# A change to a kernel

A Trainium2 kernel in Tile. Each change is traced through the code before it is run; then its result is given, and at the end why.

## The inputs

From the reference program:

~~~python
D_MODEL = 2048
BATCH = 1
SEQ = 512
DEPTH = 1
N_HEADS = 8
N_KV_HEADS = 2
HEAD_DIM = 128
ATTN_WIDTH = N_HEADS * HEAD_DIM
KV_WIDTH = N_KV_HEADS * HEAD_DIM
Q_BLOCK = 128
ROPE_THETA = 10000.0
ROPE_PAIRS = HEAD_DIM // 4
GRID_W = 64
LRU_WIDTH = D_MODEL // 2
LRU_BLOCKS = 8
LRU_BW = LRU_WIDTH // LRU_BLOCKS
LRU_C = 8.0
CONV_W = 4
CONV_PAD = (2, 1)
MIX_WIDTH = ATTN_WIDTH + LRU_WIDTH
IN_WIDTH = ATTN_WIDTH + 2 * KV_WIDTH + ATTN_WIDTH + 2 * LRU_WIDTH
SPLITS = (ATTN_WIDTH,
          ATTN_WIDTH + KV_WIDTH,
          ATTN_WIDTH + 2 * KV_WIDTH,
          2 * ATTN_WIDTH + 2 * KV_WIDTH,
          2 * ATTN_WIDTH + 2 * KV_WIDTH + LRU_WIDTH)
EPS = 1e-6
kernel_name = "hymba_griffin_axialrope_hybrid_block"
_drawn_inputs = setup_inputs
def setup_inputs(seed: int = 0) -> dict:
    key = jax.random.key(seed)
    ks = jax.random.split(key, 16)
    f32 = jnp.float32
    x = jax.random.normal(ks[0], (BATCH, SEQ, D_MODEL), f32)
    norm_w = 1.0 + 0.02 * jax.random.normal(ks[1], (D_MODEL,), f32)
    w_in = jax.random.normal(ks[2], (D_MODEL, IN_WIDTH), f32) * D_MODEL ** -0.5
    q_norm_w = 1.0 + 0.02 * jax.random.normal(ks[3], (HEAD_DIM,), f32)
    k_norm_w = 1.0 + 0.02 * jax.random.normal(ks[4], (HEAD_DIM,), f32)
    conv_w = jax.random.normal(ks[5], (CONV_W, 1, LRU_WIDTH), f32) * CONV_W ** -0.5
    conv_b = 0.01 * jax.random.normal(ks[6], (LRU_WIDTH,), f32)
    lru_wa = jax.random.normal(ks[7], (2, LRU_BLOCKS, LRU_BW, LRU_BW), f32) * LRU_BW ** -0.5
    lru_ba = 0.01 * jax.random.normal(ks[8], (2, LRU_WIDTH), f32)
    lru_wx = jax.random.normal(ks[9], (2, LRU_BLOCKS, LRU_BW, LRU_BW), f32) * LRU_BW ** -0.5
    lru_bx = 0.01 * jax.random.normal(ks[10], (2, LRU_WIDTH), f32)
    u = jax.random.uniform(ks[11], (2, LRU_WIDTH), f32, minval=0.9, maxval=0.999)
    a0 = u ** (1.0 / LRU_C)
    lru_lambda = jnp.log(a0) - jnp.log1p(-a0)
    attn_norm_w = 1.0 + 0.02 * jax.random.normal(ks[12], (ATTN_WIDTH,), f32)
    lru_norm_w = 1.0 + 0.02 * jax.random.normal(ks[13], (LRU_WIDTH,), f32)
    w_out = jax.random.normal(ks[14], (MIX_WIDTH, D_MODEL), f32) * MIX_WIDTH ** -0.5
    return {"x": x, "norm_w": norm_w, "w_in": w_in, "q_norm_w": q_norm_w, "k_norm_w": k_norm_w,
            "conv_w": conv_w, "conv_b": conv_b, "lru_wa": lru_wa, "lru_ba": lru_ba,
            "lru_wx": lru_wx, "lru_bx": lru_bx, "lru_lambda": lru_lambda,
            "attn_norm_w": attn_norm_w, "lru_norm_w": lru_norm_w, "w_out": w_out}
def setup_inputs(seed=0):
    import zlib
    import numpy as np
    out = dict(_drawn_inputs(seed))
    spreads = {}
    factors = {'norm_w': 3.044,
     'q_norm_w': 7.885,
     'k_norm_w': 7.817,
     'lru_ba': 54.462,
     'lru_bx': 42.226,
     'attn_norm_w': 31.492,
     'lru_norm_w': 29.702,
     'conv_b': 3.218}
    for name, (base, spread) in spreads.items():
        noise = np.random.default_rng([zlib.crc32(name.encode()), seed]).standard_normal(out[name].shape)
        drawn = base * np.exp(spread * noise) if base else spread * noise
        out[name] = __import__('jax').numpy.asarray(drawn.astype(out[name].dtype))
    for name, factor in factors.items():
        out[name] = (out[name] * factor).astype(out[name].dtype)
    return out
~~~

## The kernel

This version passes the check below. Parts that the changes do not touch are left out, as marked.

~~~python
import itertools
from contextlib import ExitStack
import numpy as np
import concourse.bass as bass
import concourse.tile as tile
from concourse import mybir
from concourse._compat import with_exitstack
from concourse.masks import make_identity
F32 = mybir.dt.float32
F32R = mybir.dt.float32r
AF = mybir.ActivationFunctionType
ALU = mybir.AluOpType
AX = mybir.AxisListType
P = 128
SEQ = 512
DM = 2048
KT = DM // P
NT = SEQ // P
HD = 128
NH = 8
NKV = 2
G = NH // NKV
NB = 8
EPS = 1e-6
GRID_W = 64
ROPE_PAIRS = HD // 4
ROPE_THETA = 10000.0
LRU_K2, LRU_B4 = 12, 9
ATT_K2, ATT_B4, ATT_PT = 9, 4, 2
AHEAD = 600
WARM, WARM2 = 10, 4
STEPS = 1, 3
SOON = 40
H = 256
C_Q, C_K, C_GA, C_XR, C_GL = 0, 1024, 1536, 2560, 3584
R_CW, R_CB, R_BA, R_BX, R_LAM, R_AN, R_LN, R_END = 0, 32, 40, 56, 72, 88, 96, 104
@with_exitstack
def hybrid_kernel(
    ctx: ExitStack,
    tc: tile.TileContext,
    x: bass.AP,
    norm_w: bass.AP,
    w_in: bass.AP,
    q_norm_w: bass.AP,
    k_norm_w: bass.AP,
# ... lines 46 to 53 left out
    lru_norm_w: bass.AP,
    w_out: bass.AP,
    rope: bass.AP,
    out: bass.AP,
):
    nc = tc.nc
    xf = x.rearrange("b s d -> (b s) d")
    of = out.rearrange("b s d -> (b s) d")
    pools, order = {}, {"left": [], "right": []}
    def opened(name, side):
        pools[name] = tc.alloc_tile_pool(name=name, bufs=1, side=side, reuse_waits="tile")
        order[side].append(name)
        return pools[name]
    def closed(*names):
        for name in names:
            for side in order.values():
                if side and side[-1] == name:
                    side.pop()
                    pools.pop(name).release()
    cp = opened("cp", "left")
    opened("wr", "left")
    opened("xw", "left")
    opened("end", "right").tile([P, 120], F32, tag="end", name="end")
    hring = opened("hq", "right").ring(8 * 2048, name="hring")
    aring = pools["hq"].ring(8 * 2048, name="aring")
    opened("lru", "right")
    ps = ctx.enter_context(tc.tile_pool(name="ps", bufs=4, space=bass.MemoryType.PSUM))
    dp = ctx.enter_context(tc.tile_pool(name="dp", bufs=1, space=bass.MemoryType.DRAM))
    cnt = [0]
    def nm(s):
        cnt[0] += 1
        return f"{s}_{cnt[0]}"
    def x2():
        return pools["xw"].tile([P, SEQ], F32R, tag="x2", bufs=32, name=nm("x2"))
    def work():
        return ("lru", LRU_K2, LRU_B4) if "lru" in pools else ("att", ATT_K2, ATT_B4)
    def k2(dt=F32, shape=(P, SEQ)):
        pool, n, _ = work()
        return pools[pool].tile(list(shape), dt, tag="k2", bufs=n, name=nm("k2"))
    def b4(dt=F32, shape=(P, 2, SEQ)):
        pool, _, n = work()
        return pools[pool].tile(list(shape), dt, tag="b4", bufs=n, name=nm("b4"))
    def ev():
        for pool, n in (("lru", 4), ("qkv", 8), ("fin", 4)):
            if pool in pools:
                return pools[pool].tile([P, SEQ], F32, tag="ev", bufs=n, name=nm("ev"))
    def pj():
        return ps.tile([P, SEQ], F32, tag="pj", name=nm("pj"))
    def mm():
        return ps.tile([P, SEQ], F32, tag="mm", name=nm("mm"))
    def const(shape, name, dt=F32):
        return cp.tile(list(shape), dt, tag=name, name=name)
    def f(ap):
        return ap.bitcast(F32)
    def mm3(acc, lh, ll, rh, rl, start, stop):
        nc.tensor.matmul(acc, lh, rh, start=start, stop=False)
        nc.tensor.matmul(acc, lh, rl, start=False, stop=False)
        nc.tensor.matmul(acc, ll, rh, start=False, stop=stop)
    ident = const([P, P], "ident")
    ones = const([P, P], "ones")
    nc.vector.memset(ones, 1.0)
    make_identity(nc, ident)
    nhalf = const([P, 48], "nhalf")
    nc.gpsimd.memset(nhalf, -0.5)
    nw_st = const([KT, P], "nw_st")
    vec_st = const([R_END, P], "vec_st")
    def vec_load():
        for lo, src in (
            (R_CW, conv_w.rearrange("t o (n p) -> (t o n) p", p=P)),
            (R_CB, conv_b.rearrange("(n p) -> n p", p=P)),
            (R_BA, lru_ba.rearrange("d (n p) -> (d n) p", p=P)),
            (R_BX, lru_bx.rearrange("d (n p) -> (d n) p", p=P)),
            (R_LAM, lru_lambda.rearrange("d (n p) -> (d n) p", p=P)),
            (R_AN, attn_norm_w.rearrange("(n p) -> n p", p=P)),
            (R_LN, lru_norm_w.rearrange("(n p) -> n p", p=P)),
        ):
            nc.sync.dma_start(vec_st[lo : lo + src.shape[0], :], src)
    nw = const([P, KT], "nw")
    vec = const([P, R_END], "vec")
    def columns(dst, src):
        n = src.shape[0]
        pt = mm()
        nc.tensor.transpose(pt[:, :n], src, ident[:n, :n])
        with tc.high_priority():
            nc.vector.tensor_copy(dst, pt[:, :n])
    def v1(r):
        return vec[:, r : r + 1]
    def wraw(w, r0, c0, queues=(nc.sync,)):
        raw = pools["wr"].tile([P, 2, SEQ], F32, tag="wr", bufs=3, name=nm("wr"))
        src = w[r0 : r0 + 2 * P, c0 : c0 + SEQ].rearrange("(k p) e -> p k e", p=P)
        nk = len(queues)
        for k, queue in enumerate(queues):
            ks = slice(k * 2 // nk, (k + 1) * 2 // nk)
            queue.dma_start(raw[:, ks, :], src[:, ks, :])
            yield raw
    def wraw_first(w, r0, c0, queue):
        raw = pools["wr"].tile([P, 2, SEQ], F32, tag="wr", bufs=3, name=nm("wr"))
        for k, lo, hi in ((0, 0, H), (0, H, SEQ), (1, 0, SEQ)):
            queue.dma_start(raw[:, k, lo:hi], w[r0 + k * P : r0 + (k + 1) * P, c0 + lo : c0 + hi])
            if hi == SEQ:
                yield raw
    turn_of = [0]
    def wsplit(raw, k, rounded=nc.scalar.copy, parts=1):
        turn_of[0] += k
        pool = pools["wx" if "wx" in pools and turn_of[0] % 2 else "xw"]
        hi = pool.tile([P, SEQ], F32R, tag="wh", bufs=4, name=nm("wh"))
        lo = pool.tile([P, SEQ], F32R, tag="wl", bufs=4, name=nm("wl"))
        cols = [slice(n * SEQ // parts, (n + 1) * SEQ // parts) for n in range(parts)]
        for c in cols:
            rounded(hi[:, c], raw[:, k, c])
        for c in cols:
            nc.vector.tensor_sub(lo[:, c], raw[:, k, c], f(hi[:, c]))
        return hi, lo
    def wload(w, r0, c0):
        with tc.high_priority(AHEAD):
            (raw,) = wraw(w, r0, c0)
            return [wsplit(raw, k) for k in range(2)]
    xh, xl = [None] * KT, [None] * KT
    ssq = const([P, NT, KT // 2], "ssq")
    def xload(c, queues=(nc.sync,)):
        xc = b4(shape=(P, NT, 2 * P))
        nk = len(queues)
        for k, queue in enumerate(queues):
            ks = slice(k * 2 * P // nk, (k + 1) * 2 * P // nk)
            cs = slice(c * 2 * P + ks.start, c * 2 * P + ks.stop)
            queue.dma_start(xc[:, :, ks], xf[:, cs].rearrange("(t p) d -> p t d", p=P))
            yield xc
    def xturn(xc, kk, parts=1):
        xh[kk], xl[kk] = x2(), x2()
        n = NT // parts
        for h in range(parts):
# ... lines 185 to 192 left out
            )
    def turned_x(xc, kk, parts=1):
        for rest in list(xturn(xc, kk, parts)):
            rest()
    def xsquare(xc, c):
        for t in range(NT):
            nc.vector.scalar_tensor_tensor(
                xc[:, t, :], xc[:, t, :], 1.0, xc[:, t, :], op0=ALU.mult, op1=ALU.mult,
                accum_out=ssq[:, t, c : c + 1],
            )
    def xchunk(c):
        with tc.high_priority(AHEAD):
            (xc,) = xload(c)
        yield
        with tc.high_priority(AHEAD):
            for k in range(2):
                turned_x(xc, 2 * c + k)
        xsquare(xc, c)
        yield
    def rsqrt_mean(dst, src, n, width):
        nc.gpsimd.tensor_scalar(dst, src, 1.0 / n, EPS, op0=ALU.mult, op1=ALU.add)
        nc.gpsimd.tensor_tensor(dst, dst, nhalf[:, :width], op=ALU.pow)
    rstd = const([P, NT], "rstd")
    rbc = const([P, SEQ], "rbc")
    line_sb = const([NT, P], "line_sb")
    def rows(dst, col):
        pt = mm()
        nc.tensor.transpose(pt[:NT, :P], col, ident)
        nc.vector.tensor_copy(line_sb, pt[:NT, :P])
        line = dp.tile([1, SEQ], F32, tag=nm("line"), bufs=1, name=nm("line"))
        nc.gpsimd.dma_start(line.rearrange("o (t p) -> (o t) p", p=P), line_sb)
        nc.gpsimd.dma_start(dst, line.broadcast_to([P, SEQ]))
    def xstats():
        s = const([P, NT], "xsum")
        nc.vector.reduce_sum(s, ssq, axis=AX.X)
        rsqrt_mean(rstd, s, DM, NT)
        yield
        rows(rbc, rstd)
    def proj_feat(c0, acc, first=None, given={}):
        acc += [pj() for _ in range(4)]
        for c in range(KT // 2):
            if c == 0 and first:
                for k, (wh, wl) in enumerate(first):
                    for j, (w, x_) in enumerate(((wh, xh), (wl, xh), (wh, xl))):
                        for e in range(4):
                            nc.tensor.matmul(
                                acc[e], w[:, e * P : (e + 1) * P], x_[k],
                                start=k == 0 and j == 0, stop=False,
                            )
                            if (j, e) in ((1, 1), (2, 3)):
                                yield c, 2 * k + j - 1
                        if (k, j) == (0, 0):
                            yield None
                continue
            ws = given[c] if c in given else wload(w_in, c * 2 * P, c0)
            for e in range(4):
                es = slice(e * P, (e + 1) * P)
                for k, (wh, wl) in enumerate(ws):
                    kk = 2 * c + k
                    mm3(acc[e], wh[:, es], wl[:, es], xh[kk], xl[kk], kk == 0, kk == KT - 1)
                yield c, e
    def tok_block(acc, w, r0, c0, lh, ll, nk):
        acc += [pj() for _ in range(NT)]
        for c in range(nk // 2):
            ws = wload(w, r0 + c * 2 * P, c0)
            for t in range(NT):
                ts_ = slice(t * P, (t + 1) * P)
                for k, (wh, wl) in enumerate(ws):
                    kk = 2 * c + k
                    mm3(acc[t], lh[kk][:, ts_], ll[kk][:, ts_], wh, wl, kk == 0, kk == nk - 1)
                yield c, t
    def proj_tok(c0, acc):
        yield from tok_block(acc, w_in, 0, c0, xh, xl, KT)
    def weave(fill, chain):
        for n in chain:
            for _ in range(n):
                next(fill, None)
    def drain(fill):
        for _ in fill:
            pass
    c1 = const([P, 2 * NB], "c1")
    c2 = const([P, 2 * NB], "c2")
    def lru_consts():
        lam = vec[:, R_LAM : R_LAM + 2 * NB]
        w = 2 * NB
        a, y, s, s2, acc = (const([P, w], f"lc{j}") for j in range(5))
        nc.vector.tensor_scalar(a, lam, -1.0, None, op0=ALU.mult)
        nc.vector.tensor_tensor(a, a, lam, op=ALU.max)
        nc.scalar.activation(y, a, AF.Exp, scale=-1.0)
        nc.vector.tensor_scalar(s, y, 2.0, None, op0=ALU.add)
        nc.vector.reciprocal(s, s)
        nc.vector.tensor_mul(s, s, y)
        nc.vector.tensor_mul(s2, s, s)
        nc.vector.tensor_scalar(acc, s2, 1.0 / 17, 1.0 / 15, op0=ALU.mult, op1=ALU.add)
        for j in (13, 11, 9, 7, 5, 3, 1):
            nc.vector.tensor_mul(acc, acc, s2)
            nc.vector.tensor_scalar(acc, acc, 1.0 / j, None, op0=ALU.add)
        nc.vector.tensor_mul(acc, acc, s)
        nc.vector.tensor_scalar(a, lam, -1.0, 0.0, op0=ALU.mult, op1=ALU.max)
        nc.vector.scalar_tensor_tensor(a, acc, 2.0, a, op0=ALU.mult, op1=ALU.add)
        nc.vector.tensor_scalar(c1, a, -8.0, None, op0=ALU.mult)
        nc.vector.tensor_scalar(c2, a, -4.0, None, op0=ALU.mult)
    hp, ap_ = [None] * (NB // 2), [None] * (NH // 2)
    sums = {}
    def evac_bc(acc):
        res = []
        with tc.high_priority():
            for a in acc:
                e = ev()
                nc.vector.tensor_mul(e, a, rbc)
                res.append(e)
        return res
    gate_maps = {}
    def gate_loads(half):
        for n in range(4 * half, 4 * half + 4):
            gr = k2(shape=(P, 4, P))
            with tc.high_priority(AHEAD):
                nc.sync.dma_start(gr[:, 0:2, :], lru_wa[:, n].rearrange("d c e -> c d e"))
                nc.sync.dma_start(gr[:, 2:4, :], lru_wx[:, n].rearrange("d c e -> c d e"))
            yield gr
    def lru_half(half, acc):
        grs = gate_maps.pop(half, None) or list(gate_loads(half))
        xrs = evac_bc(acc)
        for b in range(0, 4, 2):
            bs = slice(b, b + 2)
            steps = ((6, 4, 8, 4), (10, 5, 8, 5))[half][bs]
            yield from lru_pair(4 * half + b, xrs[bs], grs[bs], steps, 99 if half and b else 0)
    def lru_pair(n0, xrs, grs, steps, rest):
# ... lines 321 to 370 left out
        for b, n in enumerate((n0, n0 + 1)):
# ... lines 372 to 379 left out
            if b == 0:
                hp[n // 2] = hring.tile([P, 2, SEQ], F32, name=nm("hs"))
            nc.vector.tensor_add(hp[n // 2][:, b, :], i[:, 0, :], i[:, 1, :])
    def lru_squares():
        hsum = pools["rot"].tile([P, 2, SEQ], F32, tag="hsum", name="hsum")
        nc.scalar.activation(hsum, hp[0], AF.Square)
        for pair in hp[1:]:
            yield 2
            sq = pools["rot"].tile([P, 2, SEQ], F32, tag="hsq", bufs=1, name=nm("hsq"))
            nc.scalar.activation(sq, pair, AF.Square)
            nc.vector.tensor_add(hsum, hsum, sq)
        nc.vector.tensor_add(hsum[:, 0, :], hsum[:, 0, :], hsum[:, 1, :])
        sums["l"] = [hsum[:, 0, :]]
    def rope_consts():
        rq, rk = (pools["rope"].tile([P, NT, 2, HD], F32, name=n, tag=n) for n in ("rq", "rk"))
        for dst, src, sc in ((rk, k_norm_w, 1.0), (rq, q_norm_w, HD**-0.5)):
# ... lines 396 to 407 left out
    def evac_tok(acc, tile_of):
        res = []
        with tc.high_priority():
            for t in range(NT):
                e = tile_of()
                nc.scalar.activation(e, acc[t], AF.Identity, scale=rstd[:, t : t + 1])
                res.append(e)
        return res
    def norm_rope(es, nh, tab):
        es = [e[:, : nh * HD].rearrange("p (h d) -> p h d", d=HD) for e in es]
        rs = []
        for e in es:
            r = pools["rot"].tile([P, nh], F32, tag=f"rr{nh}", bufs=NT, name=nm("rr"))
            for h in range(nh):
                sq = pools["rot"].tile([P, HD], F32, tag="sh", bufs=1, name=nm("sh"))
                nc.scalar.activation(sq, e[:, h, :], AF.Square, accum_out=r[:, h : h + 1])
            rsqrt_mean(r, r, HD, nh)
            rs.append(r)
        for t, (e, r) in enumerate(zip(es, rs)):
            sq = pools["rot"].tile([P, nh, HD], F32, tag="sq", bufs=2, name=nm("sq"))
            nc.vector.tensor_mul(e, e, r[:, :, None].broadcast_to([P, nh, HD]))
            for s in range(2):
                nc.vector.tensor_mul(
                    sq.rearrange("p h (a s d) -> p h a s d", s=2, d=32)[:, :, :, s, :],
                    e.rearrange("p h (a s d) -> p h a s d", s=2, d=32)[:, :, :, 1 - s, :],
                    tab[:, t, 1, :].rearrange("p (a s d) -> p a s d", s=2, d=32)[:, None, :, s, :]
                    .broadcast_to([P, nh, 2, 32]),
                )
            nc.vector.tensor_mul(e, e, tab[:, t, 0, :][:, None, :].broadcast_to([P, nh, HD]))
            nc.vector.tensor_add(e, e, sq)
        return es
    kth, ktl = [None] * NKV, [None] * NKV
    vh = [None] * NT
    vl = [None] * NT
    def turn(rot, h):
        pt = mm()
        for t in range(NT):
            nc.tensor.transpose(pt[:, t * P : (t + 1) * P], rot[t][:, h, :], ident)
        return pt
    def split_ps(pt, hi, lo):
        nc.scalar.copy(hi, pt)
        nc.vector.tensor_sub(lo, pt, f(hi))
    def kv(es):
        rot = norm_rope(es, NKV, rk)
        yield 20
        opened("wx", "right")
        for t in range(NT):
            vv = es[t][:, NKV * HD :]
            vt = pools["qkv"].tile([P, 2, NKV * HD], F32R, tag="v", bufs=NT, name=nm("v"))
            vh[t], vl[t] = vt[:, 0, :], vt[:, 1, :]
            nc.scalar.copy(vh[t], vv)
            nc.vector.tensor_sub(vl[t], vv, f(vh[t]))
        yield from lru_squares()
        for h in range(NKV):
            yield (16, 4)[h]
            kt = pools["qkv"].tile([P, 2, SEQ], F32R, tag="kt", bufs=NKV, name=nm("kt"))
            kth[h], ktl[h] = kt[:, 0, :], kt[:, 1, :]
            split_ps(turn(rot, h), kth[h], ktl[h])
        r = group_rstd(sums["l"], "r_l", NB * P)
        yield 4
        rows(gbc, r)
    def turned(rot, h):
        q = b4(F32R)
        soon(split_ps, turn(rot, h), q[:, 0, :], q[:, 1, :])
        return q[:, 0, :], q[:, 1, :]
    def weights(q, g, t):
        qh, ql = q
        tt = slice(t * P, (t + 1) * P)
        sc = mm()
        mm3(sc, qh[:, tt], ql[:, tt], kth[g], ktl[g], True, True)
        return soon(softmax, sc)
    def soon(what, *given):
        with tc.high_priority(SOON):
            return what(*given)
    def softmax(sc):
        mx = pools["att"].tile([P, 1], F32, tag="mx", bufs=16, name=nm("mx"))
        nc.vector.tensor_reduce(mx, sc, axis=AX.X, op=ALU.max, negate=True)
        p = k2()
        sm = pools["att"].tile([P, 1], F32, tag="sm", bufs=16, name=nm("sm"))
        nc.scalar.activation(p, sc, AF.Exp, bias=mx, accum_out=sm)
        nc.vector.reciprocal(sm, sm)
        nc.gpsimd.tensor_scalar(p, p, sm, 0.0, op0=ALU.mult, op1=ALU.add)
        return p
    def turn_weights(p, t, pth, ptl):
        tt = slice(t * P, (t + 1) * P)
        pt = mm()
        for s in range(NT):
            nc.tensor.transpose(pt[:, s * P : (s + 1) * P], p[:, s * P : (s + 1) * P], ident)
        p3 = pt.rearrange("p (s q) -> p s q", q=P)
        soon(split_ps, p3, pth[:, :, tt], ptl[:, :, tt])
    def values(h, pth, ptl):
        gs = slice(h // G * HD, (h // G + 1) * HD)
        o = mm()
        for s in range(NT):
            mm3(o, vh[s][:, gs], vl[s][:, gs], pth[:, s, :], ptl[:, s, :], s == 0, s == NT - 1)
        if h % 2 == 0:
            ap_[h // 2] = aring.tile([P, 2, SEQ], F32, name=nm("av"))
        av, asum = ap_[h // 2][:, h % 2, :], sums["a"]
        nc.vector.tensor_copy(av, o)
        if h == 0:
            nc.scalar.activation(asum, av, AF.Square)
        else:
            sq = k2()
            nc.scalar.activation(sq, av, AF.Square)
            nc.gpsimd.tensor_add(asum, asum, sq)
    def attention(rots):
        qs, ps_, pts = {h: turned(rots[0], h) for h in range(2)}, {}, {}
        yield 13
        for d in range(2 * NH + 3):
            h, half = divmod(d - 4, 2)
            if h >= 0 and half == 0:
                values(h, *pts.pop(h))
            h, half = divmod(d - 2, 2)
            if 0 <= h < NH:
                if half == 0:
                    pts[h] = [
                        pools["att"].tile([P, NT, SEQ], F32R, tag="pt", bufs=ATT_PT, name=nm("pt"))
                        for _ in range(2)
                    ]
                for t in (2 * half, 2 * half + 1):
                    turn_weights(ps_.pop((h, t)), t, *pts[h])
            h, half = divmod(d, 2)
            if h < NH:
                if half == 1 and h + 2 < NH:
                    qs[h + 2] = turned(rots[(h + 2) // G], (h + 2) % G)
                for e, t in enumerate((2 * half, 2 * half + 1)):
                    ps_[h, t] = weights(qs[h], h // G, t)
                    yield STEPS[e]
            elif d < 2 * NH + 2:
                yield sum(STEPS)
            else:
                yield 0
    def gate(gs, pairs, row, sig):
        for e, g in enumerate(gs):
            if e == 0 or sig is not k2:
                ss = [sig() for _ in gs] if sig is k2 else [sig()]
                for s, src in zip(ss, gs if sig is k2 else [g]):
                    nc.scalar.activation(s, src, AF.Silu)
            s = ss[e] if sig is k2 else ss[0]
            yield 4
            dst = pairs[e // 2][:, e % 2, :]
            nc.vector.scalar_tensor_tensor(
                dst, dst, v1(row + e), s, op0=ALU.mult, op1=ALU.mult
            )
    def fin_s(shape=(P, SEQ)):
        return pools["fin"].tile(list(shape), F32, tag="s", bufs=2, name=nm("s"))
    def group_rstd(src, name, n):
        pr = mm()
        for t in range(NT):
            for k, part in enumerate(src):
                nc.tensor.matmul(
                    pr[:, t : t + 1], part[:, t * P : (t + 1) * P], ones[:, 0:1],
                    start=k == 0, stop=k == len(src) - 1,
                )
        r = const([P, NT], name)
        nc.vector.tensor_copy(r, pr[:, :NT])
        rsqrt_mean(r, r, n, NT)
        return r
    gbc = const([P, SEQ], "gbc")
    def normed(pair):
        nc.vector.tensor_mul(pair, pair, gbc[:, None, :].broadcast_to([P, 2, SEQ]))
    P1, Q6, Q5, Q7, P2, Q3, Q4 = (0, 0), (5, 5), (4, 3), (3, 4), (2, 2), (6, 1), (1, 6)
    def halves(t):
        return t.rearrange("p k (j e) -> p (k j) e", e=H)
    def combine(src, op):
        res = pools["fin"].tile([P, 4, H], F32, tag="t4", bufs=2, name=nm("t4"))
# ... lines 574 to 583 left out
    def seven(src, op, hi, lo):
        src = halves(src)
        res = combine(src, op)
        yield
        for to, part in ((slice(0, 3), src[:, 1:4]), (slice(3, 7), res)):
            nc.scalar.copy(hi[:, to], part)
            nc.vector.tensor_sub(lo[:, to], part, f(hi[:, to]))
            yield
    def kept(pool, n=7):
        return [pool.tile([P, n, H], F32R, tag=t, bufs=1, name=t) for t in (nm("mh"), nm("ml"))]
    mixed = [[(NH + 2 * q) * P, None] for q in range(4)] + [[2 * q * P, None] for q in range(4)]
    NW, WF = 7, 3
    wn = [0]
    def operand(src):
        i = wn[0] % NW
        wn[0] += 1
        pool = pools["fin" if i < WF else "out"]
        hi, lo = (
            pool.tile([P, SEQ], F32R, tag=f"{t}{i}", bufs=1, name=nm(t)) for t in ("oh", "ol")
        )
        nc.scalar.copy(hi, src)
        nc.vector.tensor_sub(lo, src, f(hi))
        return hi, lo
    def load(src):
        tag, n = ("rw", 10) if "out" in pools else ("wr", 3)
        pool = pools["out" if "out" in pools else "wr"]
        raw = pool.tile([P, SEQ], F32, tag=tag, bufs=n, name=nm(tag))
        nc.sync.dma_start(raw, src)
        return raw
    def blk(i, k, j):
        r0 = mixed[i][0] + k * P
        return w_out[r0 : r0 + P, j * SEQ : (j + 1) * SEQ]
    TA, TB, TC, TD = range(4)
    tsum = [
        [dp.tile([P, 2, SEQ], F32, tag=f"ts{c}{k}", bufs=1, name=nm("ts")) for k in range(4)]
        for c in range(4)
    ]
    def sums_in_dram():
        def two(c, k, j):
            r0 = mixed[2 * c][0]
            w = w_out[r0 : r0 + 4 * P, j * SEQ : (j + 1) * SEQ]
            return w.rearrange("(n k p) e -> p k n e", k=2, p=P)[:, k]
        def put(c, t, src):
            nc.gpsimd.dma_start(tsum[c][t], src)
        def add(c, t, src):
            nc.gpsimd.dma_start(tsum[c][t], src, accum_op=ALU.add)
        for c0 in (0, 2):
            cs = (c0, c0 + 1)
            for c in cs:
                yield put(c, TA, two(c, 0, 1))
                yield put(c, TB, two(c, 1, 0))
            for c in cs:
                yield add(c, TA, two(c, 0, 0))
                yield add(c, TB, two(c, 0, 0))
            for c in cs:
                yield put(c, TC, tsum[c][TA])
            for c in cs:
                yield add(c, TC, two(c, 1, 0))
            for c in cs:
                yield put(c, TD, tsum[c][TC])
            for c in cs:
                yield add(c, TD, two(c, 1, 1))
    def out_loads(g, second, i):
        add = nc.vector.tensor_add
        if g == 0:
            t = [tsum[i // 2][k][:, i % 2, :] for k in range(4)]
            for src in (
                (blk(i, 1, 1), blk(i, 1, 0), t[TD]) if second else (blk(i, 0, 1), t[TC], t[TA], t[TB])
            ):
                yield load(src)
        elif not second:
            b12, b11, b21 = load(blk(i, 0, 3)), load(blk(i, 0, 2)), load(blk(i, 1, 2))
            yield b12
            add(b12, b12, b11)
            kept_c[i] = aring.tile([P, SEQ], F32, name=nm("tc"))
            add(kept_c[i], b12, b21)
            add(b11, b11, b21)
            yield kept_c[i]
            yield b12
            yield b11
        else:
            b22, b21 = load(blk(i, 1, 3)), load(blk(i, 1, 2))
            yield b22
            add(kept_c[i], kept_c[i], b22)
            yield b21
            yield kept_c[i]
    kept_c = {}
    PASS = (((0, "P1"), (5, "Q6"), (4, "Q5"), (3, "Q7")), ((2, "P2"), (6, "Q3"), (1, "Q4")))
    TAIL, PIECES, LAST_USE = 2, 13, 22
    def uses():
        for g in range(2):
            for second in range(2):
                ops = len(PASS[second])
                for i in range(8 - TAIL):
                    for k in range(ops):
                        yield g, second, k, i
                for k in range(ops):
                    for i in range(8 - TAIL, 8):
                        yield g, second, k, i
    order_ = list(uses())
    ready, src_of, todo_ = {}, {}, [0]
    def prepare(upto):
        while todo_[0] < min(upto, len(order_)):
            g, second, k, i = use = order_[todo_[0]]
            todo_[0] += 1
            if (g, second, i) not in src_of:
                src_of[g, second, i] = out_loads(g, second, i)
            ready[use] = operand(next(src_of[g, second, i]))
    def residual(g):
        for t in range(NT):
            nc.sync.dma_start(xts[g][t], xf[t * P : (t + 1) * P, 2 * g * SEQ : 2 * (g + 1) * SEQ])
    def residual_tiles():
        return [
            pools["out"].tile([P, 2 * SEQ], F32, tag="xt", bufs=NT, name=nm("xt")) for _ in range(NT)
        ]
    def store(g, t, j, part=slice(0, SEQ), queue=None):
        cs = slice(j * SEQ + part.start, j * SEQ + part.stop)
        os_ = slice(2 * g * SEQ + cs.start, 2 * g * SEQ + cs.stop)
        (queue or nc.gpsimd).dma_start(of[t * P : (t + 1) * P, os_], xts[g][t][:, cs])
    xts = {}
    def outputs(work):
        bank, tmp, at, held, kept_back = {}, {}, [0], [], []
        def take(key):
            bank[key] = pj() if at[0] % 8 >= 4 else mm()
            at[0] += 1
            return bank[key]
        def tm(tag, s):
            tmp[tag, s] = fin_ev()
            return tmp[tag, s]
        def fin_ev():
            return pools["fin"].tile([P, SEQ], F32, tag="ev", bufs=4, name=nm("ev"))
        def done(g, name, s, half=None):
            xt = xts[g]
            b00, b01 = xt[s][:, :SEQ], xt[s][:, SEQ:]
# ... lines 718 to 742 left out
            else:
                hs = slice(half * H, (half + 1) * H)
                v.tensor_add(b01[:, hs], bank[name, s, half][:, :H], b01[:, hs])
                store(g, s, 1, hs, (nc.sync, nc.scalar)[half])
        def mult(use, s, half=None):
            g, second, k, i = use
            a, name = PASS[second][k]
# ... lines 750 to 787 left out
    ctx.enter_context(tc.manual_schedule(engines={mybir.EngineType.PE}))
    a1, a2, a3, a4, a5 = [], [], [], [], []
    warm, wv = mm(), ones.bitcast(mybir.dt.bfloat16)
    def busy(n):
        for _ in range(n):
            nc.tensor.matmul(warm[:, : 2 * P], wv[:, :P], wv, start=True, stop=True)
# ... lines 794 to 796 left out
    s1.enter_context(tc.manual_schedule(engines={mybir.EngineType.SP}))
    s2 = ExitStack()
    s2.enter_context(
        tc.manual_schedule(engines={mybir.EngineType.Activation, mybir.EngineType.DVE})
# ... lines 801 to 804 left out
        xs, ws = xload(0, queues), wraw_first(w_in, 0, C_XR, nc.sync)
        nc.scalar.dma_start(nw_st, norm_w.rearrange("(k p) -> k p", p=P))
        xc, raw = next(xs), next(ws)
# ... lines 808 to 819 left out
    for step in proj_feat(C_XR, a1, first, given):
        if step is None:
            with tc.high_priority():
                first.append(wsplit(raw, 1))
                turned_x(xc, 1)
            xsquare(xc, 0)
            next(next(loads), None)
            given[1] = wload(w_in, 2 * P, C_XR)
            continue
        c, e = step
        if (e == 0 or e == 2) and c:
            next(next(loads, iter(())), None)
        if (e, c) == (2, 0) or (e == 1 and c) or (e, c) in ((3, 1), (3, 2)):
            next(next(turns, iter(())), None)
        if (c, e) == (1, 2):
            given[2] = wload(w_in, 4 * P, C_XR)
            s2.close()
        if (c, e) == (2, 3):
            vec_load()
        if (c, e) == (5, 3):
            columns(vec, vec_st)
        if c == KT // 2 - 2 and e in (0, 1):
            with tc.high_priority():
                next(stats, None)
            gate_maps.setdefault(0, []).extend(itertools.islice(maps, 2))
    s1.close()
    lru_consts()
    jobs = sums_in_dram()
    fill = proj_feat(C_XR + SEQ, a2)
    weave(fill, lru_half(0, a1))
    drain(fill)
    rq, rk = rope_consts()
    kvs = []
    def kv_proj():
        yield from proj_tok(C_K, a3)
        kvs.extend(
            evac_tok(
                a3, lambda: pools["rope"].tile([P, SEQ], F32, tag="kv", bufs=NT, name=nm("kv"))
            )
        )
    weave(kv_proj(), lru_half(1, a2))
    closed("lru")
    opened("rot", "left")
    opened("qkv", "right")
    rots = []
    def q_proj(c0, acc):
        yield from proj_tok(c0, acc)
        rots.append(norm_rope(evac_tok(acc, ev), G, rq))
    def both():
        yield from q_proj(C_Q, a4)
        yield from q_proj(C_Q + SEQ, a5)
    fill = both()
    weave(fill, kv(kvs))
    drain(fill)
    closed("rot", "rope", "wx")
    sums["a"] = pools["qkv"].tile([P, SEQ], F32, tag="asum", name="asum")
    opened("att", "right")
    late = []
    def gates():
        todo = iter(())
        for n, (c0, row) in enumerate(((C_GL, R_LN), (C_GL + SEQ, R_LN + 4), (C_GA, R_AN))):
            acc, wait = [], 8 * (n > 0)
            for k, _ in enumerate(proj_feat(c0, acc)):
                if 32 * n + k >= 16 and k % 2 == 0:
                    next(jobs, None)
                if n == 0 and k >= 16 and k % 4 == 0:
                    normed(hp[k // 4 - 4])
                if wait == 0:
                    wait = next(todo, 99)
                wait -= 1
                yield
            if n < 2:
                todo = gate(evac_bc(acc), hp[2 * n : 2 * n + 2], row, k2)
            else:
                late.extend(evac_bc(acc))
    fill = gates()
    with tc.manual_schedule(engines={mybir.EngineType.Pool}):
        weave(fill, attention(rots))
        for _ in range(6):
            next(fill)
    r = group_rstd([sums["a"]], "r_a", NH * HD)
    closed("att", "qkv")
    opened("fin", "right")
    for _ in range(3):
        next(fill)
    rows(gbc, r)
    def build(i, pair, where):
        mixed[i][1] = hi, lo = where(7)
        return seven(pair, ALU.subtract, hi, lo)
    for q in range(4):
        for _ in range(2):
            next(fill, None)
        drain(build(q, hp[q], lambda n: kept(pools["fin"])))
    drain(fill)
    def later():
        for pair in ap_[:2]:
            normed(pair)
        yield 6
        todo = gate(late, ap_[:2], R_AN, fin_s)
        for _ in range(3):
            yield next(todo)
        drain(
            build(4, ap_[0], lambda n: [hring.tile([P, n, H], F32R, name=nm(t)) for t in ("mh", "ml")])
        )
        yield from todo
        for pair in ap_[2:]:
            normed(pair)
    acc = []
    fill = proj_feat(C_GA + SEQ, acc)
    weave(fill, later())
    drain(fill)
    gs = evac_bc(acc)
    with tc.high_priority(AHEAD):
        prepare(2)
    closed("xw", "wr")
    opened("out", "left")
    last_mixed = [kept(pools["out"]) for _ in range(3)]
    with tc.high_priority(AHEAD):
        prepare(NW - 1)
    xts[0] = residual_tiles()
    def last_gates():
        yield from build(5, ap_[1], lambda n: last_mixed[0])
        for i in (6, 7):
            for e in range(2):
                k = 2 * (i - 6) + e
                sg, dst = fin_s(), ap_[i - 4][:, e, :]
                nc.scalar.activation(sg, gs[k], AF.Silu)
                nc.vector.scalar_tensor_tensor(
                    dst, dst, v1(R_AN + 4 + k), sg, op0=ALU.mult, op1=ALU.mult
                )
                yield
            yield from build(i, ap_[i - 4], lambda n: last_mixed[i - 5])
    with tc.manual_schedule(
        engines={mybir.EngineType.Activation, mybir.EngineType.DVE, mybir.EngineType.SP}
# ... lines 954 to 957 left out
def _rope_table():
    s = np.arange(SEQ)
    row = (s // GRID_W).astype(np.float32)
    col = (s % GRID_W).astype(np.float32)
    ex = -np.arange(ROPE_PAIRS, dtype=np.float32) / np.float32(ROPE_PAIRS)
    inv = np.power(np.float32(ROPE_THETA), ex).astype(np.float32)
    ar, ac = row[:, None] * inv[None, :], col[:, None] * inv[None, :]
    cos = [np.cos(ar), np.cos(ar), np.cos(ac), np.cos(ac)]
    sin = [-np.sin(ar), np.sin(ar), -np.sin(ac), np.sin(ac)]
    return np.stack([np.concatenate(cos, 1), np.concatenate(sin, 1)], 1).astype(np.float32)
_INS = [
# ... lines 969 to 971 left out
def kernel(**inputs):
# ... lines 973 to 977 left out
    for name, a in given + [("rope", _rope_table())]:
        arrays[f"in_{name}_dram"] = a
        args.append(
            nc.dram_tensor(
# ... lines 982 to 984 left out
    args.append(nc.dram_tensor("out_0_dram", (1, SEQ, DM), F32, kind="ExternalOutput").ap())
# ... lines 986 to 990 left out
~~~

## The check

Each version is built for the chip and then run in the instruction-level simulator with its race detector on. The run must end, and the outputs must be finite and agree with the reference within bounds. A version can fail by a data race, a semaphore race, a deadlock, NaN or inf, wrong values, a read of memory that it has not written, or a refusal by the build. The simulator fills memory that was never written with NaN and refuses most reads of bytes that still belong to an earlier tile. Tile gives a tile its slot at its first write; tiles of one tag take their slots in the order in which the code first writes them, while other ready work may be reordered; a deadlock over slots is found when the kernel is built. The race detector takes semaphore waits and drains, with what follows from them, as order. Queue order serves between TensorE's matmuls and transposes, except in the row-tile case below; on another engine it does not order a compute instruction's write after an earlier compute instruction's read, whatever the distance. It also counts as data races, when nothing orders them, two engines on one PSUM bank and 32-partition quadrant, reads included; two matmuls from different row tiles of one tiling mode into one bank and quadrant; and two Pool instructions in which different Q7 cores both read or both write the same 16 partitions, the cores being counted from each operand's start partition. A wait on an engine's compute instruction covers its earlier compute instructions. Most reads of SBUF or PSUM bytes last written under another tensor's name are refused, padding included.

## Change 1, to the kernel above

~~~diff
--- before.py
+++ after.py
@@ -26,11 +26,12 @@
 ROPE_PAIRS = HD // 4
 ROPE_THETA = 10000.0
 LRU_K2, LRU_B4 = 12, 9
-ATT_K2, ATT_B4, ATT_PT = 9, 4, 2
+ATT_K2, ATT_B4, ATT_PT = 7, 3, 2
 AHEAD = 600
 WARM, WARM2 = 10, 4
-STEPS = 1, 3
+STEPS = (1, 3), (1, 2)
 SOON = 40
+XS_FIRST = 2
 H = 256
 C_Q, C_K, C_GA, C_XR, C_GL = 0, 1024, 1536, 2560, 3584
 R_CW, R_CB, R_BA, R_BX, R_LAM, R_AN, R_LN, R_END = 0, 32, 40, 56, 72, 88, 96, 104
@@ -94,7 +95,7 @@
         pool, _, n = work()
         return pools[pool].tile(list(shape), dt, tag="b4", bufs=n, name=nm("b4"))
     def ev():
-        for pool, n in (("lru", 4), ("qkv", 8), ("fin", 4)):
+        for pool, n in (("lru", 4), ("qkv", 10), ("fin", 4)):
             if pool in pools:
                 return pools[pool].tile([P, SEQ], F32, tag="ev", bufs=n, name=nm("ev"))
     def pj():
@@ -115,7 +116,8 @@
     make_identity(nc, ident)
     nhalf = const([P, 48], "nhalf")
     nc.gpsimd.memset(nhalf, -0.5)
-    nw_st = const([KT, P], "nw_st")
+    nw_st = k2(shape=(KT, P))
+    marks = [const([P, 16], f"mark{n}") for n in range(8)]
     vec_st = const([R_END, P], "vec_st")
     def vec_load():
         for lo, src in (
@@ -228,6 +230,16 @@
         rsqrt_mean(rstd, s, DM, NT)
         yield
         rows(rbc, rstd)
+    jobs, job_of = {}, [0]
+    def paced(ws):
+        if "all" in jobs:
+            wl = ws[1][1]
+            for _ in range(2 if job_of[0] % 5 == 3 else 1):
+                m = marks[job_of[0] % len(marks)]
+                job_of[0] += 1
+                nc.vector.tensor_copy(m[:, 0:1], f(wl[:, 0:1]))
+                nc.gpsimd.tensor_copy(m[:, 8:9], m[:, 0:1])
+                next(jobs["all"], None)
     def proj_feat(c0, acc, first=None, given={}):
         acc += [pj() for _ in range(4)]
         for c in range(KT // 2):
@@ -245,6 +257,7 @@
                             yield None
                 continue
             ws = given[c] if c in given else wload(w_in, c * 2 * P, c0)
+            paced(ws)
             for e in range(4):
                 es = slice(e * P, (e + 1) * P)
                 for k, (wh, wl) in enumerate(ws):
@@ -255,6 +268,7 @@
         acc += [pj() for _ in range(NT)]
         for c in range(nk // 2):
             ws = wload(w, r0 + c * 2 * P, c0)
+            paced(ws)
             for t in range(NT):
                 ts_ = slice(t * P, (t + 1) * P)
                 for k, (wh, wl) in enumerate(ws):
@@ -447,6 +461,7 @@
     def split_ps(pt, hi, lo):
         nc.scalar.copy(hi, pt)
         nc.vector.tensor_sub(lo, pt, f(hi))
+    r_lru = []
     def kv(es):
         rot = norm_rope(es, NKV, rk)
         yield 20
@@ -463,9 +478,7 @@
             kt = pools["qkv"].tile([P, 2, SEQ], F32R, tag="kt", bufs=NKV, name=nm("kt"))
             kth[h], ktl[h] = kt[:, 0, :], kt[:, 1, :]
             split_ps(turn(rot, h), kth[h], ktl[h])
-        r = group_rstd(sums["l"], "r_l", NB * P)
-        yield 4
-        rows(gbc, r)
+        r_lru.append(group_rstd(sums["l"], "r_l", NB * P))
     def turned(rot, h):
         q = b4(F32R)
         soon(split_ps, turn(rot, h), q[:, 0, :], q[:, 1, :])
@@ -503,7 +516,7 @@
         if h % 2 == 0:
             ap_[h // 2] = aring.tile([P, 2, SEQ], F32, name=nm("av"))
         av, asum = ap_[h // 2][:, h % 2, :], sums["a"]
-        nc.vector.tensor_copy(av, o)
+        nc.scalar.copy(av, o)
         if h == 0:
             nc.scalar.activation(asum, av, AF.Square)
         else:
@@ -512,7 +525,7 @@
             nc.gpsimd.tensor_add(asum, asum, sq)
     def attention(rots):
         qs, ps_, pts = {h: turned(rots[0], h) for h in range(2)}, {}, {}
-        yield 13
+        yield 10
         for d in range(2 * NH + 3):
             h, half = divmod(d - 4, 2)
             if h >= 0 and half == 0:
@@ -532,9 +545,9 @@
                     qs[h + 2] = turned(rots[(h + 2) // G], (h + 2) % G)
                 for e, t in enumerate((2 * half, 2 * half + 1)):
                     ps_[h, t] = weights(qs[h], h // G, t)
-                    yield STEPS[e]
+                    yield STEPS[half][e]
             elif d < 2 * NH + 2:
-                yield sum(STEPS)
+                yield 3
             else:
                 yield 0
     def gate(gs, pairs, row, sig):
@@ -618,15 +631,23 @@
         [dp.tile([P, 2, SEQ], F32, tag=f"ts{c}{k}", bufs=1, name=nm("ts")) for k in range(4)]
         for c in range(4)
     ]
-    def sums_in_dram():
-        def two(c, k, j):
-            r0 = mixed[2 * c][0]
-            w = w_out[r0 : r0 + 4 * P, j * SEQ : (j + 1) * SEQ]
-            return w.rearrange("(n k p) e -> p k n e", k=2, p=P)[:, k]
+    gsum = [
+        [dp.tile([P, 2, SEQ], F32, tag=f"gs{c}{k}", bufs=1, name=nm("gs")) for k in range(4)]
+        for c in range(4)
+    ]
+    dsum = [dp.tile([P, 4, 2, H], F32, tag=f"ds{c}", bufs=1, name=nm("ds")) for c in range(4)]
+    def two_of(w, r0, c0, k):
+        w = w[r0 : r0 + 4 * P, c0 : c0 + SEQ]
+        return w.rearrange("(n k p) e -> p k n e", k=2, p=P)[:, k]
+    def two_out(c, k, j):
+        return two_of(w_out, mixed[2 * c][0], j * SEQ, k)
+    def two_gl(c, k, j):
+        return two_of(w_in, 4 * c * P, C_GL + j * SEQ, k)
+    def sums_in_dram(sum_, two):
         def put(c, t, src):
-            nc.gpsimd.dma_start(tsum[c][t], src)
+            nc.gpsimd.dma_start(sum_[c][t], src)
         def add(c, t, src):
-            nc.gpsimd.dma_start(tsum[c][t], src, accum_op=ALU.add)
+            nc.gpsimd.dma_start(sum_[c][t], src, accum_op=ALU.add)
         for c0 in (0, 2):
             cs = (c0, c0 + 1)
             for c in cs:
@@ -636,13 +657,22 @@
                 yield add(c, TA, two(c, 0, 0))
                 yield add(c, TB, two(c, 0, 0))
             for c in cs:
-                yield put(c, TC, tsum[c][TA])
+                yield put(c, TC, sum_[c][TA])
             for c in cs:
                 yield add(c, TC, two(c, 1, 0))
             for c in cs:
-                yield put(c, TD, tsum[c][TC])
+                yield put(c, TD, sum_[c][TC])
             for c in cs:
                 yield add(c, TD, two(c, 1, 1))
+    def x_sums(i):
+        z, d = zs[i % 2], ds_[i % 2]
+        for k in range(2):
+            nc.vector.tensor_add(z[:, k, :], f(xh[2 * i + k]), f(xl[2 * i + k]))
+        src, a = halves(z), nc.vector.tensor_tensor
+        a(d[:, 0:2], src[:, 0:1].broadcast_to([P, 2, H]), src[:, 1:3], op=ALU.subtract)
+        a(d[:, 2], src[:, 1], d[:, 1], op=ALU.subtract)
+        a(d[:, 3], src[:, 3], d[:, 2], op=ALU.subtract)
+        nc.gpsimd.dma_start(dsum[i // 2][:, :, i % 2, :], d)
     def out_loads(g, second, i):
         add = nc.vector.tensor_add
         if g == 0:
@@ -844,7 +874,14 @@
             gate_maps.setdefault(0, []).extend(itertools.islice(maps, 2))
     s1.close()
     lru_consts()
-    jobs = sums_in_dram()
+    zs, ds_ = ([aring.tile([P, 4 * H], F32, name=nm(t)) for _ in range(2)] for t in ("z", "d"))
+    zs = [z.rearrange("p (k t) -> p k t", k=2) for z in zs]
+    ds_ = [d.rearrange("p (k t) -> p k t", k=4) for d in ds_]
+    s3 = ExitStack()
+    s3.enter_context(tc.manual_schedule(engines={mybir.EngineType.Pool}))
+    for i in range(XS_FIRST):
+        x_sums(i)
+    jobs["all"] = itertools.chain(sums_in_dram(gsum, two_gl), sums_in_dram(tsum, two_out))
     fill = proj_feat(C_XR + SEQ, a2)
     weave(fill, lru_half(0, a1))
     drain(fill)
@@ -867,35 +904,151 @@
         rots.append(norm_rope(evac_tok(acc, ev), G, rq))
     def both():
         yield from q_proj(C_Q, a4)
-        yield from q_proj(C_Q + SEQ, a5)
+        for n, _ in enumerate(q_proj(C_Q + SEQ, a5)):
+            if n % 4 == 3 and n // 4 + XS_FIRST < KT // 2:
+                x_sums(n // 4 + XS_FIRST)
+            yield
     fill = both()
     weave(fill, kv(kvs))
     drain(fill)
+    s3.close()
     closed("rot", "rope", "wx")
     sums["a"] = pools["qkv"].tile([P, SEQ], F32, tag="asum", name="asum")
     opened("att", "right")
-    late = []
+    late, halves_of, per_step = [], {}, []
+    draws = [aring.tile([P, 2, H], F32, name=nm("draw")) for _ in range(2)]
+    PRODUCTS = (
+        ("P1", (0, 1), (0, 1)), ("Q6", 2, TC), ("P2", (1, 1), (1, 1)), ("Q5", 1, TA),
+        ("Q3", 3, (1, 0)), ("Q7", 0, TB), ("Q4", (1, 0), TD),
+    )
+    def product_done(name, banks):
+        v, t = nc.vector, halves_of
+        with tc.high_priority():
+            for s, bank in enumerate(banks):
+                if name == "P1":
+                    t["a", s] = ev()
+                    nc.scalar.copy(t["a", s], bank)
+                elif name == "Q6":
+                    t["b", s] = ev()
+                    v.tensor_sub(t["b", s], bank, t["a", s])
+                elif name == "P2":
+                    v.tensor_add(t["a", s], bank, t["a", s])
+                elif name == "Q5":
+                    t["c", s] = ev()
+                    v.tensor_add(t["c", s], bank, t["b", s])
+                elif name == "Q3":
+                    t["d", s] = ev()
+                    v.tensor_add(t["d", s], bank, t["c", s])
+                elif name == "Q7":
+                    v.tensor_add(t["c", s], bank, t["c", s])
+                    v.tensor_add(t["b", s], bank, t["b", s])
+                else:
+                    v.tensor_sub(t["b", s], bank, t["b", s])
+    def gl_units():
+        banks, nd = [pj(), pj()], 0
+        for name, left, right in PRODUCTS:
+            for c in range(4):
+                with tc.high_priority(AHEAD):
+                    raw = pools["wr"].tile([P, 2, SEQ], F32, tag="wr", bufs=3, name=nm("wr"))
+                    nc.sync.dma_start(
+                        raw, gsum[c][right] if isinstance(right, int) else two_gl(c, *right)
+                    )
+                    if isinstance(left, int):
+                        draw = draws[nd % 2]
+                        nd += 1
+                        nc.sync.dma_start(draw, dsum[c][:, left])
+                        dh, dl = (
+                            pools["att"].tile([P, 2, H], F32R, tag=t, bufs=2, name=nm(t))
+                            for t in ("dh", "dl")
+                        )
+                        nc.scalar.copy(dh, draw)
+                        nc.vector.tensor_sub(dl, draw, f(dh))
+                    ws = [wsplit(raw, n) for n in range(2)]
+                for n, (wh, wl) in enumerate(ws):
+                    i = 2 * c + n
+                    for s, bank in enumerate(banks):
+                        if isinstance(left, int):
+                            lh, ll = (t[:, n, s * P : (s + 1) * P] for t in (dh, dl))
+                        else:
+                            k, t = left
+                            ts_ = slice(t * H + s * P, t * H + (s + 1) * P)
+                            lh, ll = xh[2 * i + k][:, ts_], xl[2 * i + k][:, ts_]
+                        mm3(bank, lh, ll, wh, wl, i == 0, i == KT // 2 - 1)
+                    if i == KT // 2 - 1:
+                        product_done(name, banks)
+                    yield name if i == KT // 2 - 1 else None
+    def ga_units(part, res):
+        banks = [pj(), pj()]
+        for c in range(KT // 2):
+            with tc.high_priority(AHEAD):
+                raw = pools["wr"].tile([P, 2, SEQ], F32, tag="wr", bufs=3, name=nm("wr"))
+                src = w_in[c * 2 * P : (c + 1) * 2 * P, C_GA + part * H : C_GA + (part + 1) * H]
+                nc.sync.dma_start(raw[:, :, :H], src.rearrange("(k p) e -> p k e", p=P))
+                wh, wl = (
+                    pools["xw"].tile([P, SEQ], F32R, tag=t, bufs=4, name=nm(t)) for t in ("wh", "wl")
+                )
+                wh, wl = (t.rearrange("p (k e) -> p k e", k=2) for t in (wh, wl))
+                nc.scalar.copy(wh, raw[:, :, :H])
+                nc.vector.tensor_sub(wl, raw[:, :, :H], f(wh))
+            for e, bank in enumerate(banks):
+                es = slice(e * P, (e + 1) * P)
+                for k in range(2):
+                    kk = 2 * c + k
+                    mm3(
+                        bank, wh[:, k, es], wl[:, k, es], xh[kk], xl[kk], kk == 0, kk == KT - 1
+                    )
+                if c == KT // 2 - 1 and e == 1:
+                    res.extend(evac_bc(banks))
+                yield None
+    def lru_gates(j):
+        tiles = [halves_of[n, s] for n in (("c", "d"), ("b", "a"))[j] for s in range(2)]
+        for t, tile_ in enumerate(tiles):
+            nc.scalar.activation(tile_, tile_, AF.Silu, scale=rstd[:, t : t + 1])
+        yield
+        for t, tile_ in enumerate(tiles):
+            nc.scalar.activation(tile_, tile_, AF.Identity, scale=r_lru[0][:, t : t + 1])
+        yield
+        for m in range(4):
+            pt = mm()
+            for t, tile_ in enumerate(tiles):
+                nc.tensor.transpose(
+                    pt[:, t * P : (t + 1) * P], tile_[:, m * P : (m + 1) * P], ident
+                )
+            dst = hp[2 * j + m // 2][:, m % 2, :]
+            nc.vector.scalar_tensor_tensor(
+                dst, dst, v1(R_LN + 4 * j + m), pt, op0=ALU.mult, op1=ALU.mult
+            )
+            yield
+    def heads_gates(res):
+        for g in res:
+            nc.scalar.activation(g, g, AF.Silu)
+        yield
+        for e, g in enumerate(res):
+            dst = ap_[0][:, e, :]
+            nc.vector.scalar_tensor_tensor(
+                dst, dst, v1(R_AN + e), g, op0=ALU.mult, op1=ALU.mult
+            )
+            yield
+    PLAN = "uuuuG" "uuuuG" "uuuuG" "uuGuuG" "uuGuuG" "uuuuG" "uuuu" "HHHHHHHH"
     def gates():
+        early = []
+        units = {"u": gl_units(), "G": ga_units(0, early), "H": ga_units(1, late)}
         todo = iter(())
-        for n, (c0, row) in enumerate(((C_GL, R_LN), (C_GL + SEQ, R_LN + 4), (C_GA, R_AN))):
-            acc, wait = [], 8 * (n > 0)
-            for k, _ in enumerate(proj_feat(c0, acc)):
-                if 32 * n + k >= 16 and k % 2 == 0:
-                    next(jobs, None)
-                if n == 0 and k >= 16 and k % 4 == 0:
-                    normed(hp[k // 4 - 4])
-                if wait == 0:
-                    wait = next(todo, 99)
-                wait -= 1
-                yield
-            if n < 2:
-                todo = gate(evac_bc(acc), hp[2 * n : 2 * n + 2], row, k2)
+        for n, unit in enumerate(itertools.chain.from_iterable((u, u) for u in PLAN)):
+            done = next(units[unit])
+            if n % 3 == 0:
+                next(jobs["all"], None)
+            if done == "Q4":
+                todo = itertools.chain(todo, lru_gates(1))
+            elif unit == "G" and len(early) == 2 and n == PLAN.rindex("G") * 2 + 1:
+                todo = itertools.chain(lru_gates(0), heads_gates(early))
             else:
-                late.extend(evac_bc(acc))
+                next(todo, None)
+            yield
     fill = gates()
     with tc.manual_schedule(engines={mybir.EngineType.Pool}):
         weave(fill, attention(rots))
-        for _ in range(6):
+        for _ in range(8):
             next(fill)
     r = group_rstd([sums["a"]], "r_a", NH * HD)
     closed("att", "qkv")
@@ -915,9 +1068,8 @@
         for pair in ap_[:2]:
             normed(pair)
         yield 6
-        todo = gate(late, ap_[:2], R_AN, fin_s)
-        for _ in range(3):
-            yield next(todo)
+        todo = gate(late, ap_[1:2], R_AN + 2, fin_s)
+        yield next(todo)
         drain(
             build(4, ap_[0], lambda n: [hring.tile([P, n, H], F32R, name=nm(t)) for t in ("mh", "ml")])
         )
~~~

### Trace

1. The diff, hunk by hunk.
 - Constants: `ATT_K2, ATT_B4` go from 9, 4 to 7, 3; `STEPS` becomes a pair of pairs; `XS_FIRST = 2` is new.
 - `ev()`: the "qkv" count goes from 8 to 10 slots.
 - `nw_st` becomes a `k2` tile of "lru"; eight `marks` tiles [128, 16] are added to "cp".
 - `paced`: one vector copy, one Pool copy and one DRAM job per weight load.
 - `kv`: `rows(gbc, r)` is removed; `r_lru` keeps the column form.
 - `values`: the copy out of PSUM moves to ScalarE. `attention`: first yield 10, tail yield 3.
 - DRAM tiles `gsum` and `dsum` are added; `sums_in_dram` takes its target and source; `x_sums` forms four differences of x.
 - Main body: `zs`, `ds_` and `draws` come from `aring`; Pool gets a manual schedule; `x_sums` is woven into Q.
 - `gates` is rewritten: seven products for GL on two `pj` banks, GA in two halves on two banks each, and new gate functions. `later` gates only `ap_[1]`.

2. Is the seven-product algebra right? `halves(z)` numbers k*2+t, so src0=A11, src1=A21, src2=A12, src3=A22. Then d0=A11-A21, d1=A11-A12, d2=A21-A11+A12 and d3=A22-d2. The weight sums are TA=B11+B12, TB=B11+B21, TC=TA+B21, TD=TC+B22.
 - a = A21·B12 + A22·B22 = C22.
 - b after Q6 is A21(B11+B21)+(A12-A11)(B11+B12+B21).
 - c after Q5 is A21·B11+A21·B21+(A12-A11)B21; adding Q3 gives d = A21·B11+A22·B21 = C21; adding Q7 gives c = C11.
 - b after Q7 is A12(B11+B12+B21)-A11·B12, and Q4-b = C12.
 `lru_gates` takes ("c","d") for j=0 and ("b","a") for j=1, which matches. Values are right.

3. Are the generators long enough? PLAN holds 28 u, 8 G and 8 H. Doubled, that is 56, 16 and 16 units. `gl_units` yields 7·4·2=56, and `ga_units` yields 8·2=16 for each part. No StopIteration arises.

4. Are the DRAM sums written before they are read? Each `sums_in_dram` has 32 jobs. `paced` runs 8+8+16=32 times before `gates`, with five jobs per four calls: 40 jobs. All of `gsum` is therefore traced before `gl_units` reads it, and the 30 calls with `n % 3 == 0` cover the remaining 24 of `tsum`. `x_sums` runs for i=0,1 and then for 2 to 7 in the second Q projection, so `dsum` is complete.

5. Does `aring` hold? `zs` and `ds_` take 4·4096 = 16384 bytes, the whole ring. `draws` takes 4096 and `ap_` 4·4096, so `ap_[3]` falls on `draws`. It is first written at h=6, d=16, after 10+8·7=66 units. The last `draws` read is for Q7, whose units end at n=61 (PLAN indices 27 to 30 are n=54 to 61). The order is consistent.

6. Does moving the norm keep the values? `heads_gates` multiplies `ap_[0]` before `normed`, but the factors commute, and the Square of heads 0 and 1 is traced at d=4 and d=6, before n=64. `r_lru` scales per token before the transpose. VectorE reads `pt` as its only PSUM tensor, which satisfies the limit of one PSUM tensor input that the Trainium skill's page "PSUM — Partial Sum Buffer" states.

7. Slots of tag "ev" in "qkv": who holds the ten? "lru" is closed before the Q projections, so `evac_tok(acc, ev)` draws from "qkv": four tiles for `C_Q` and four for `C_Q + SEQ`. `norm_rope` returns views of these tiles in `rots`, so eight slots stay live into attention. The first four are read by `turn(rot, h)` for heads 0 to 3, each of which reads all four tiles `rot[t]`. None of the eight can be released before the transposes of head 3.

8. Where are the new "ev" tiles taken? P1 is units n=0 to 7 (PLAN "uuuu" doubled). At n=7, `t["a", s] = ev()` takes slots 9 and 10, and a lives until `lru_gates(1)`. G is n=8, 9. Q6 is n=10 to 17, and at n=17 `t["b", s] = ev()` needs an eleventh tile. Its writer is `v.tensor_sub(t["b", s], bank, t["a", s])`, which is also what empties the Q6 banks.

9. When is head 3 turned? Units consumed by `weave`:
 - `yield 10`: n=0 to 9.
 - d=0, STEPS[0]=(1,3): n=10, then 11 to 13.
 - d=1 turns head 2 (`qs[h + 2]`, h=0), then (1,2): n=14, then 15, 16.
 - d=2, (1,3): n=17, then 18 to 20.
 - d=3, h=1, half=1: `qs[3] = turned(rots[0], 3)`, before that d's own yields.
 So head 3's transposes follow unit n=20 in the code.

10. What is unit n=20? PLAN index 10 is the first u of the third group. n=18 and 19 are G, so n=20 is the first unit of P2 (c=0, n=0, i=0). It issues `mm3(bank, lh, ll, wh, wl, i == 0, ...)` with start true on both banks. `banks, nd = [pj(), pj()], 0` is run once, so P2 overwrites the very banks that Q6 filled, and its first matmul must wait for the Q6 `tensor_sub` to have read banks[0].

11. Can anything break the wait? PE is under `tc.manual_schedule(engines={mybir.EngineType.PE})` for the rest of the kernel, so its order is the code's: Q6, G, P2's first matmuls, then head 3's transposes. The chain is:
 - P2's first matmul waits for the subtraction that writes ("b", 0);
 - that subtraction waits for an "ev" slot;
 - the earliest slot to be released is one of `rots[0]`, after head 3's transposes;
 - those stand behind P2's first matmul on PE.
 Could another slot free earlier? `rots[1]` is read last for head 7 at d=11, and the a tiles last to the end of `gates`. `high_priority` changes no PE order here. The two G banks are separate tiles and return no "ev" slot; `early` takes two more only at n=63. The cycle has no way out.

12. Could the count be off by one? Unit n=20 runs if 21 units precede d=3: 10+4+3+4=21, numbered 0 to 20. P2 begins at 8+2+8+2=20. The overlap is exactly one unit, and both banks are written within it, so the miss is real.

13. Remaining places. The two columns of each mark tile are copied on the same partitions, and `nw_st` fits a "lru" k2 slot. The total SBUF space cannot be formed, because a pool is opened in lines left out. These add no earlier failure that the printed lines show.

14. Weighing: values, generator lengths and DRAM order hold. The slot cycle in steps 7 to 12 does not depend on timing and should be met when Tile schedules the kernel. The forecast is a deadlock over the "ev" slots, reported at build.

Verdict before the run: it deadlocks (chance of passing: 6 in 100).

### Result

The version deadlocked.

~~~text
DeadlockException: Deadlock detected!
Tile ev_620_3028 (needed by I-3029, InstTensorTensor from kernel.py::933) is waiting for a slot of tag 'ev' of pool 'qkv' (bufs=10); all of that tag's slots are held by ev_426_2174, ev_427_2176, ev_428_2178, ev_429_2180, ev_503_2617, ev_504_2619, ev_505_2621, ev_506_2623, ev_559_2814, ev_560_2816.
Tile dh_734_3491 (needed by I-3493, InstTensorCopy from kernel.py::964) is waiting for a slot of tag 'dh' of pool 'att' (bufs=2); all of that tag's slots are held by dh_691_3318, dh_712_3401.
Tile wh_662_3196 (needed by I-3198, InstTensorCopy from kernel.py::165) is waiting for a slot of tag 'wh' of pool 'xw' (bufs=4); all of that tag's slots are held by wh_630_3064, wh_632_3068, wh_647_3131, wh_649_3135.
Tile wr_690_3315 (needed by I-3316, InstDMACopy from kernel.py::953) is waiting for a slot of tag 'wr' of pool 'wr' (bufs=3); all of that tag's slots are held by wr_661_3194, wr_670_3228, wr_683_3286.
If the tiles on a line above must be live at the same time, raise bufs= for their tag or give some of them another tag.
  line 1138, in kernel: with tile.TileContext(nc) as tc:
~~~

## Trying a fix

Steps 7 to 12 found this fault. The waiting tile `ev_620_3028` is `t["b", 0]`; the holders are `ev_426` to `ev_429` and `ev_503` to `ev_506` of `rots`, then a's `ev_559` and `ev_560`. The dh, wh and wr lines follow. `yield 10` lets n=20 precede head 3.

~~~diff
--- before.py
+++ after.py
@@ -526,5 +526,5 @@
     def attention(rots):
         qs, ps_, pts = {h: turned(rots[0], h) for h in range(2)}, {}, {}
-        yield 10
+        yield 9
         for d in range(2 * NH + 3):
             h, half = divmod(d - 4, 2)
@@ -1049,5 +1049,5 @@
     with tc.manual_schedule(engines={mybir.EngineType.Pool}):
         weave(fill, attention(rots))
-        for _ in range(8):
+        for _ in range(9):
             next(fill)
     r = group_rstd([sums["a"]], "r_a", NH * HD)
~~~

Head 3 now follows n=19, so its transposes free four slots before P2: b and c fit. Head 7 precedes n=48, so d at n=51 and `early` at n=63 also fit in ten. `range(9)` keeps 80 units before "qkv" closes, so `lru_gates(1)` ends inside it. No space is added. The risk left is a space total that rests on left-out lines, or a race or deadlock that the first one hid. Chance of passing: 70 in 100.

The patched version passed the check.

The run confirms that the ten "ev" slots now suffice; the patched version was not run on a chip. The space total and races, named as risks, raised nothing. The patch cures the fault. It gives up one unit of projection work ahead of d=0 and moves it to the tail, after `attention`. No run tested `range(9)` alone; by count it keeps the last step of `lru_gates(1)`, unit 79, before "qkv" closes. The printed lines show no second place to mend.

## Why change 1 failed

Tile gives a tile its slot at its first write, and a full tag yields one only when an old tile's last access, in this case its last reader, has been ordered. Here that reader is a TensorE transpose, so under the manual TensorE schedule it must precede any matmul that waits for the new tile's writer.

Before the change, head 3's turn followed 13+4+4+4 = 25 units, while `evac_bc(acc)` first asked for an "ev" tile after 32. The first four slots were free by then.

On a chip. The build stops while the instructions are being ordered, so no program exists and nothing reaches a chip.

The trace in hindsight. The forecast was right, by the true cause. Steps 7 to 12 decided it, and the run of the patched version bears out their count: one unit fewer before head 3's turn was enough.

Step 11 has one false clause, "the a tiles last to the end of `gates`": `lru_gates(1)` last reads them at unit 79, while `gates` runs to 87. The cycle stands, since 79 is far past unit 20. Step 1 is also loose on `paced`: "one vector copy, one Pool copy and one DRAM job per weight load" leaves out the calls that do two of each, which step 4's five jobs per four calls counts.

Step 13 left the space sum open on left-out lines; the patched version, which adds no space, passed.

To carry over. When a change lets a woven generator take tiles from a tag whose slots other live tiles hold, number the units and check, for each new tile, that some old tile's last reader neither stands nor waits, in the fixed TensorE order, behind a matmul that needs the new tile's writer.
